# A change to a kernel

A Trainium2 kernel in raw Bass. Each change is traced through the code before it is run; then its result is given, and at the end why.

## The inputs

From the reference program:

~~~python
D_MODEL = 1024
BATCH = 1
SEQ = 1024
DEPTH = 2
CTX_LEN = 256
GRID_W = 64
NORM_EPS = 1e-6
N_MOD = 6
MIX_WIDTH = D_MODEL
SC_WIDTH = MIX_WIDTH // 2
SC_CONV = 3
SC_PAD_LEFT = 1
GLA_HEADS = 4
GLA_VALUE = MIX_WIDTH // 2
GLA_DV = GLA_VALUE // GLA_HEADS
GLA_DK = GLA_DV // 2
GLA_KEY = GLA_HEADS * GLA_DK
GLA_RANK = 16
GLA_TAU = 16.0
GLA_CHUNK = 64
EVEN_SIZES = (SC_WIDTH, SC_WIDTH, SC_WIDTH, GLA_KEY, GLA_VALUE)
EVEN_KV_SIZES = (GLA_KEY, GLA_VALUE, GLA_RANK, GLA_RANK)
EVEN_KV_START = 3 * SC_WIDTH + GLA_KEY + GLA_VALUE
EVEN_IN = EVEN_KV_START + GLA_KEY + GLA_VALUE + 2 * GLA_RANK
EVEN_OUT = SC_WIDTH + GLA_VALUE
LRU_WIDTH = MIX_WIDTH // 2
LRU_HEADS = 4
LRU_HEAD_DIM = LRU_WIDTH // LRU_HEADS
LRU_CONV = 4
LRU_PAD_LEFT = 2
LRU_C = 8.0
SG_WIDTH = MIX_WIDTH // 2
SG_GROUPS = 4
SG_GROUP_DIM = SG_WIDTH // SG_GROUPS
SG_CHUNK = 128
ODD_SIZES = (LRU_WIDTH, LRU_WIDTH, SG_WIDTH, SG_WIDTH)
ODD_IN = 2 * LRU_WIDTH + 2 * SG_WIDTH
N_EXPERTS = 16
~~~

The reference program's inputs, by name, type and shape:

~~~text
x: float32 [1, 1024, 1024]
c: float32 [1, 1024]
ctx: float32 [1, 256, 1024]
c_ctx: float32 [1024]
ada_w: float32 [2, 1024, 6144]
ada_b: float32 [2, 6144]
norm_mix_g: float32 [2, 1024]
norm_ffn_g: float32 [2, 1024]
norm_final_g: float32 [1024]
ev_w_in: float32 [1, 1024, 3104]
ev_conv_w: float32 [1, 3, 512]
ev_conv_b: float32 [1, 512]
ev_decay_up: float32 [1, 2, 16, 256]
ev_decay_b: float32 [1, 2, 256]
ev_norm_g: float32 [1, 512]
ev_w_out: float32 [1, 1024, 1024]
od_w_in: float32 [1, 1024, 2048]
od_conv_w: float32 [1, 4, 512]
od_conv_b: float32 [1, 512]
od_gate_a_w: float32 [1, 2, 4, 128, 128]
od_gate_a_b: float32 [1, 2, 512]
od_gate_x_w: float32 [1, 2, 4, 128, 128]
od_gate_x_b: float32 [1, 2, 512]
od_lambda: float32 [1, 2, 512]
od_sg_norm_g: float32 [1, 512]
od_sg_w: float32 [1, 4, 128, 128]
od_sg_b: float32 [1, 4, 128]
od_w_out: float32 [1, 1024, 1024]
moe_router: float32 [2, 1024, 16]
moe_w_gate: float32 [2, 16, 1024, 1024]
moe_w_up: float32 [2, 16, 1024, 1024]
moe_w_down: float32 [2, 16, 1024, 1024]
~~~

## The kernel

This version passes the check below. Parts that the changes do not touch are left out, as marked.

~~~python
from contextlib import ExitStack
import concourse.bass as bass
from concourse import mybir
F32 = mybir.dt.float32
F32R = mybir.dt.float32r
U32 = mybir.dt.uint32
ALU = mybir.AluOpType
ACT = mybir.ActivationFunctionType
AXX = mybir.AxisListType.X
P = 128
D = 1024
KC = D // P
TL = 8
TC = 2
NT = TL + TC
T = NT * P
LAT = TL * P
CTX = TC * P
BANK = 512
# ... lines 20 to 28 left out
NE = 16
CAPL = 2 * LAT // NE
CAPC = 2 * CTX // NE
UNIT = 2048
WS = 3
EU = 12
E_BG, E_CG, E_XA, E_Q, E_G, E_K, E_V, E_LR = 0, 512, 1024, 1536, 1792, 2304, 2560, 3072
# ... lines 36 to 44 left out
def build(nc, I, out, upto=99, dbg=None):
    ctx = ExitStack()
    with ctx:
# ... lines 48 to 55 left out
        ident = sb("ident", P)
# ... lines 57 to 85 left out
        R_C, R_Cr = sb_twice("R_C", KC * T)
# ... lines 87 to 108 left out
        vln = R_M[:, 9216:13312].rearrange("p (t n) -> p t n", t=TL)
# ... lines 110 to 112 left out
        cat1 = R_C[:, 0:8192].rearrange("p (k t) -> p k t", k=KC)
        gatew = R_C[:, 8192:10240].rearrange("p (m j) -> p m j", m=16)
        affT = R_M[:, 14336:15360]
        raw = [R_M[:, UNIT * s:UNIT * (s + 1)] for s in range(7)] + [R_H[:, 0:UNIT]]
# ... lines 117 to 120 left out
        xT = [R_C[:, 1280 * i:1280 * (i + 1)].rearrange("p (k c) -> p k c", k=KC) for i in range(2)]
        hidT = R_C[:, 2560:3840].rearrange("p (k c) -> p k c", k=KC)
        xlo = [R_Cr[:, 1280 * i:1280 * (i + 1)].rearrange("p (k c) -> p k c", k=KC) for i in range(2)]
        hidlo = R_Cr[:, 2560:3840].rearrange("p (k c) -> p k c", k=KC)
        xg = R_C[:, 3840:4864]
        xgc = R_C[:, 4864:5888]
        tmc = R_C[:, 5888:6400]
        silx = R_C[:, 6400:6912]
        hidc = R_C[:, 6912:7424]
        outc = R_C[:, 7424:8448]
# ... lines 131 to 136 stand in the diff
            return ps[:, 3 * s:3 * s + 3, :].rearrange("p b n -> p (b n)")[:, 0:n]
        xres = nc.dram_tensor("xres", [T, D], F32).ap()
        xnd = nc.dram_tensor("xnd", [T, D], F32).ap()
        x_rows = I["x"].rearrange("b t d -> (b t) d")
        c_rows = I["ctx"].rearrange("b t d -> (b t) d")
        def tok_tile(src_lat, src_ctx, t):
            return src_lat[t * P:(t + 1) * P, :] if t < TL else src_ctx[(t - TL) * P:(t - TL + 1) * P, :]
        ev_in = I["ev_w_in"].rearrange("l (k p) n -> (l p) k n", p=P)
        od_in = I["od_w_in"].rearrange("l (k p) n -> (l p) k n", p=P)
        def ada_unit(l, g, k):
            return ("ada", l, g, k), I["ada_w"][l, k * P:(k + 1) * P, g * 2048:(g + 1) * 2048]
        def col_unit(name, src, col):
# ... lines 149 to 162 stand in the diff
            slot_of.append(slot)
        index = {key: i for i, (key, _) in enumerate(stream)}
        n_in_slot = [slot_of[:i + 1].count(slot_of[i]) for i in range(len(stream))]
        before = [max([j for j in range(i) if slot_of[j] == slot_of[i]], default=None) for i in range(len(stream))]
        assert slot_of[index[("v0",)]] + 1 == slot_of[index[("v1",)]]
# ... lines 168 to 179 left out
        jobs = even_jobs + odd_jobs
        n_even_jobs = len(even_jobs)
        emptied = {"act": [0], "dve": [0]}
        for j in jobs:
            for e in emptied:
                emptied[e].append(emptied[e][-1] + (j[3] == e))
        job_at = {j[:2] + (i >= n_even_jobs,): i for i, j in enumerate(jobs)}
        norm0 = {"mix0": 0, "ffn0": NT, "mix1": 2 * NT, "ffn1": 3 * NT, "final": 3 * NT + TL}
        def sems(names):
            return [sem(n) for n in names.split()]
# ... lines 190 to 195 stand in the diff
        s_xl = sems("s_xl0 s_xl1")
        s_ss, s_sq, s_xn, s_tp, s_hd, s_ha = sems("s_ss s_sq s_xn s_tp s_hd s_ha")
        s_job, s_ja, s_jd, s_vm, s_ve = sems("s_job s_ja s_jd s_vm s_ve")
        s_dx, s_dl, s_eb, s_qk = sems("s_dx s_dl s_eb s_qk")
        s_kt, s_kc, s_up, s_tst, s_sin = sems("s_kt s_kc s_up s_tst s_sin")
        s_at, s_am, s_o, s_osq, s_ms, s_rs, s_of = sems("s_at s_am s_o s_osq s_ms s_rs s_of")
        s_wo = sems("s_wo0 s_wo1")
        s_y, s_x1, s_ob = sems("s_y s_x1 s_ob")
        s_dsc, s_cv, s_sw, s_cat, s_sge, s_lru = sems("s_dsc s_cv s_sw s_cat s_sge s_lru")
        s_el = [sem(f"s_el{i}") for i in range(8)]
        s_hi, s_lo, s_mm, s_txh, s_txl = sems("s_hi s_lo s_mm s_txh s_txl")
        s_gd, s_gdc, s_gi, s_gic, s_si, s_sic = sems("s_gd s_gdc s_gi s_gic s_si s_sic")
        s_tx, s_txd, s_txa, s_sil, s_hid, s_hidc = sems("s_tx s_txd s_txa s_sil s_hid s_hidc")
        s_c1, s_c2, s_c3, s_c4, s_c5, s_c6, s_c7 = sems("s_c1 s_c2 s_c3 s_c4 s_c5 s_c6 s_c7")
        s_th, s_thd, s_tha, s_eo, s_eoc, s_sc, s_scc = sems("s_th s_thd s_tha s_eo s_eoc s_sc s_scc")
        s_gw, s_sgt, s_sgc, s_xc, s_vg, s_vn, s_vs, s_vq = sems("s_gw s_sgt s_sgc s_xc s_vg s_vn s_vs s_vq")
        s_sg, s_lc, s_le, s_lv, s_lq, s_l1, s_l2 = sems("s_sg s_lc s_le s_lv s_lq s_l1 s_l2")
        s_gf, s_fin = sems("s_gf s_fin")
        s_xst, s_nst = sems("s_xst0 s_xst1"), sem("s_nst")
        s_lg, s_mx, s_ex, s_af, s_aft, s_afc = sems("s_lg s_mx s_ex s_af s_aft s_afc")
        s_tk, s_tkt, s_idx, s_rt = sems("s_tk s_tkt s_idx s_rt")
# ... lines 217 to 238 left out
        for n in range(norm0["final"] + TL):
            xl_count[n] = n // 2 + 1
        stored = [n for n in range(norm0["final"] + TL)
# ... lines 242 to 247 left out
        unit_jobs = {}
        for i, (key, _) in enumerate(stream):
            if key[0] == "ada":
                n_ada += 1
                used_when.append((s_used, n_ada))
            elif key[0] in ("v0", "v1"):
                used_when.append((s_vm, NT))
            elif key[0] in ("w0", "w1"):
                used_when.append((s_vm, NT + TL))
            else:
                kind, half = ("k", 0) if key[0] in "kq" else (key[0][:-1], int(key[0][-1]))
                kind = key[0] if key[0] in "kq" else kind
                unit_jobs[i] = [job_at[(kind, 2 * half + h, i >= n_even)] for h in range(2)]
                used_when.append((s_job, unit_jobs[i][1] + 1))
        SPLIT = [(0, BANK), (BANK, BANK), (2 * BANK, T - 2 * BANK)]
        def cols(c0, n):
            return bass.ts(c0, n)
        def unit_in(pe, i):
            pe.wait_ge(s_load[slot_of[i]], 16 * n_in_slot[i])
# ... lines 267 to 273 stand in the diff
                                ring[slot_of[i]][:, q * BANK:(q + 1) * BANK], start=(k == 0), stop=(k == KC - 1))
            ins.then_inc(s_used, 1)
        def ada_rows(pe, a):
            pe.wait_ge(s_adar, a + 1)
            pe.wait_ge(s_vc, 2) if a == 0 else pe.wait_ge(s_adac, a)
            for j in range(4):
                ins = pe.transpose(ps[:, 7, j * P:(j + 1) * P], rowtmp[:, j * P:(j + 1) * P], ident[:, :])
            ins.then_inc(s_adat, 1)
        def before_mixer(n):
# ... lines 283 to 288 stand in the diff
                pe.wait_ge(s_hd, last + 1)
                pe.wait_ge(s_ha, last + 1)
            for k in range(KC):
                ins = pe.transpose(ps[:, bank + k // 4, (k % 4) * P:(k % 4 + 1) * P], normed(n)[:, k * P:(k + 1) * P],
                                   ident[:, :])
# ... lines 294 to 300 left out
        def job(pe, j, i, half):
            n = jobs[j][2]
            banks_free(pe, j)
            unit_in(pe, i)
            w = ring[slot_of[i]].rearrange("p (k n) -> p k n", k=KC)
            for c0, cn in SPLIT:
                if c0 >= n:
                    break
                for k in range(KC):
                    ins = pe.matmul(wide(j % 2, n)[:, c0:c0 + cn], w[:, k, half * P:(half + 1) * P],
                                    hT[:, k, c0:c0 + cn], start=(k == 0), stop=(k == KC - 1))
            ins.then_inc(s_job, 1)
        def v_tile(pe, t, unit):
            v2 = R_W[:, UNIT * slot_of[unit]:UNIT * slot_of[unit] + 2 * UNIT].rearrange(
# ... lines 315 to 320 left out
        def pe_start(pe):
# ... lines 322 to 324 left out
            pe.transpose(ps[:, 7, P:P + 96], adab_row[0:96, :], ident[0:96, 0:96]).then_inc(s_vt, 1)
# ... lines 326 to 328 left out
            ada_rows(pe, 0)
            for t in range(NT):
                norm_transposes(pe, t, 2 * (t % 2), t - 2 if t >= 2 else None)
        def pe_even(pe):
# ... lines 333 to 341 left out
            for half in range(2):
                job(pe, j, index[("k",)], half)
# ... lines 344 to 351 left out
            unit_in(pe, index[("v0",)])
            unit_in(pe, index[("v1",)])
            pe.wait_ge(s_adar, 1)
            pe.wait_ge(s_adac, 1)
            for t in range(NT):
# ... lines 357 to 374 stand in the diff
            for p in range(2):
                pe.wait_ge(s_qk, p + 1)
                for g in range(5):
# ... lines 378 to 383 left out
                    for q in range(4):
                        t, r = 2 * g + q // 2, q % 2
                        ins = pe.transpose(ps[:, n % 2, q * P:(q + 1) * P], BX[:, 2 * r + p, t * P:(t + 1) * P],
                                           ident[:, :])
# ... lines 388 to 417 left out
                def outputs(g):
# ... lines 419 to 437 left out
                    ins.then_inc(s_o, 1)
# ... lines 439 to 463 left out
        def pe_wout(pe, l):
# ... lines 465 to 473 left out
            else:
                pe.wait_ge(s_cat, 1)
                pe.wait_ge(s_sge, TL)
                pe.wait_ge(s_ja, emptied["act"][len(jobs)])
            src = cat if l == 0 else cat1
            for i in range(nt + 3):
                if i < nt:
                    if i >= 2:
                        pe.wait_ge(s_x1, r0 + i - 1)
                    for c in range(2):
                        for k in range(KC):
                            ins = pe.matmul(ps[:, 4 + 2 * (i % 2) + c, :], src[:, k, i * P:(i + 1) * P],
                                            wout[:, k, c * BANK:(c + 1) * BANK], start=(k == 0), stop=(k == KC - 1))
                    ins.then_inc(s_y, 1)
# ... lines 488 to 501 left out
                if i >= 3:
                    t = i - 3
                    pe.wait_ge(s_af, r0 + t + 1)
                    if t >= 1:
# ... lines 506 to 511 stand in the diff
        def act_root(act, n):
            b = n % 2
# ... lines 514 to 516 left out
        def columns(l, w, k, t):
            c = 0 if t < TL else 1
# ... lines 519 to 536 left out
        def dve_norm(dve, own, n):
            b = n % 2
            dve.wait_ge(s_sq, n + 1)
            own.do(nc.vector.reciprocal(st[:, 4 * b + 2:4 * b + 3], st[:, 4 * b + 1:4 * b + 2]))
# ... lines 541 to 548 stand in the diff
            if a == 0:
                dve.wait_ge(s_zero, 2)
# ... lines 551 to 561 stand in the diff
            dve.wait_ge(s_adac, a + 1)
            if g in (0, 2):
                w_, blk, v0 = (0, 8, VEC["mix_g"]) if g == 0 else (1, 32, VEC["ffn_g"])
                s3 = scg[:, :].rearrange("p (m w) -> p m w", w=2)
                i0 = (l * 2 + w_) * KC
                for w in range(2):
                    ins = nc.vector.scalar_tensor_tensor(out=s3[:, i0:i0 + KC, w],
                                                         in0=m3[:, 48 * l + blk:48 * l + blk + KC, w], scalar=1.0,
                                                         in1=vcol[:, v0 + l * KC:v0 + (l + 1) * KC],
                                                         op0=ALU.add, op1=ALU.mult)
                ins.then_inc(s_scg, 1)
        def act_even_job(act, own, j):
            kind, b, n, who = jobs[j]
            act.wait_ge(s_job, j + 1)
            w = wide(j % 2, n)
            if kind == "lr":
                ins = nc.scalar.copy(lrT[0:32, :], w[0:32, :])
            elif kind == "k":
                ins = nc.scalar.copy(kT[:, b, :], w)
            elif kind == "q":
                ins = nc.scalar.mul(qT[:, b, :], w, DK ** -0.5)
            elif kind == "g":
                ins = nc.scalar.activation(cat[:, 4 + b, :], w, ACT.Silu)
            elif kind == "cg":
                if b >= 2:
                    act.wait_ge(s_cv, b - 1)
                ins = nc.scalar.copy(TMP[b % 2], w)
# ... lines 589 to 611 left out
        def dve_even_job(dve, own, j):
            kind, b, n, who = jobs[j]
            dve.wait_ge(s_job, j + 1)
            w = wide(j % 2, n)
            if kind == "bg":
                dve.wait_ge(s_cv, b + 1)
                nc.vector.tensor_tensor(cat[:, b, :], cat[:, b, :], w, ALU.mult).then_inc(s_jd, 1)
                return
            p = TMP[b % 2]
            dve.wait_ge(s_ja, emptied["act"][job_at[("cg", b, False)] + 1])
            nc.vector.tensor_tensor(p, p, w, ALU.mult).then_inc(s_jd, 1)
            dve.wait_ge(s_jd, emptied["dve"][j + 1])
            w0 = VEC["ev_conv_w"] + b
            tap = [vcol[:, w0 + 4 * i:w0 + 4 * i + 1] for i in range(3)]
            o = cat[:, b, :]
            own.do(nc.vector.tensor_scalar(o, p, tap[1], vcol[:, VEC["ev_conv_b"] + b:VEC["ev_conv_b"] + b + 1],
                                           ALU.mult, ALU.add))
            for src, dst in (((0, GRID - 1), (1, GRID)), ((1, GRID), (0, GRID - 1))):
                tp = tap[0] if dst[0] == 1 else tap[2]
                p3 = p[:, 0:LAT].rearrange("p (r x) -> p r x", x=GRID)[:, :, src[0]:src[1]]
                o3 = o[:, 0:LAT].rearrange("p (r x) -> p r x", x=GRID)[:, :, dst[0]:dst[1]]
                nc.vector.scalar_tensor_tensor(out=o3, in0=p3, scalar=tp, in1=o3, op0=ALU.mult, op1=ALU.add)
                s0, d0 = (0, 1) if dst[0] == 1 else (1, 0)
                pc, oc = p[:, LAT + s0:LAT + s0 + CTX - 1], o[:, LAT + d0:LAT + d0 + CTX - 1]
                ins = nc.vector.scalar_tensor_tensor(out=oc, in0=pc, scalar=tp, in1=oc, op0=ALU.mult, op1=ALU.add)
                own.mark(ins) if dst[0] != 1 else own.do(ins)
            ins2 = nc.vector.engine_nop() if False else None
            dve.wait_ge(s_dv, own.n)
            dve.sem_inc(s_cv, 1)
# ... lines 641 to 662 left out
        def act_gla(act, own):
            act_exps(act, 0)
            act_exps(act, 1)
            for p in range(2):
# ... lines 667 to 679 left out
                def squares(g):
                    n = 5 * p + g
                    act.wait_ge(s_o, n + 1)
# ... lines 683 to 700 left out
        def dve_gla(dve, own):
# ... lines 702 to 705 left out
            for p in range(2):
# ... lines 707 to 725 left out
                def mask_scores(g):
                    n = 5 * p + g
                    dve.wait_ge(s_at, n + 1)
                    if n >= 2:
                        dve.wait_ge(s_o, n - 1)
# ... lines 731 to 772 left out
        def act_gates(act, l):
            for m, (row, _, _) in enumerate(gate_rows(l)):
                n0 = (0 if l == 0 else 4) + m
                act.wait_ge(s_bcp, KC * (n0 + 1))
                nc.scalar.copy(bc[:, row * D:(row + 1) * D], ps[:, 0:2, :].rearrange("p b n -> p (b n)")).then_inc(s_bc, 1)
        def dve_wout(dve, own, l):
# ... lines 779 to 782 left out
            if l == 0:
                dve.wait_ge(s_o, 10)
            own.do(nc.vector.memset(affT[0:ne, :], -1.0))
            for i in range(nt + 3):
                if i < nt:
                    n = n0 + i
                    dve.wait_ge(s_y, r0 + i + 1)
# ... lines 790 to 793 left out
                    nc.vector.tensor_tensor(XB[n % 2], XB[n % 2], y, ALU.add).then_inc(s_x1, 1)
# ... lines 795 to 809 left out
                if i >= 3:
                    t = i - 3
                    dve.wait_ge(s_aft, r0 + t + 1)
                    dst = affT[0:NE, t * P:(t + 1) * P] if t < TL else affT[32:48, (t - TL) * P:(t - TL + 1) * P]
# ... lines 814 to 822 left out
            dve.wait_ge(s_tkt, l + 1)
            nc.vector.tensor_copy(icolT[:, 0:NE], ps[:, 3, 0:NE])
# ... lines 825 to 830 stand in the diff
            for i in range(nt + 3):
                if 1 <= i <= nt:
                    act_blocks(act, n0 + i - 1, l, 1, i - 1, 0)
                if i < nt:
                    n = n0 + i
                    act.wait_ge(s_x1, r0 + i + 1)
# ... lines 837 to 840 left out
                if 2 <= i <= nt + 1:
                    t, b, s0 = i - 2, 16 + 4 * (i % 2), 32 * (i % 2)
                    act.wait_ge(s_mx, r0 + t + 1)
                    if t >= 2:
# ... lines 845 to 856 stand in the diff
                sp.wait_ge(s_of, 10)
            else:
                sp.wait_ge(s_job, len(jobs))
                sp.wait_ge(s_vm, NT + TL)
                sp.dma_start(wout[:, 0:6, :], w[:, 0:6, :]).then_inc(s_wo[0], 16)
# ... lines 862 to 867 stand in the diff
                    if i >= 2:
                        sp.wait_ge(s_xst[n % 2], 16 * xst_count[n - 2])
                        sp.wait_ge(s_xn, n - 1)
                    elif l == 1:
                        sp.wait_ge(s_xn, n0)
                    sp.dma_start(XB[n % 2], tok_tile(sl, sc_, i)).then_inc(s_xl[n % 2], 16)
                if i >= 1:
                    t, n = i - 1, n0 + i - 1
                    sp.wait_ge(s_x1, r0 + t + 1)
# ... lines 877 to 882 stand in the diff
        def act_square(act, n):
            if not before_mixer(n):
                act.wait_ge(s_tp, n)
            squares = R_C[:, 3 * D:4 * D] if before_mixer(n) else XN
            nc.scalar.activation(squares, XB[n % 2], ACT.Square, accum_out=st[:, 4 * (n % 2):4 * (n % 2) + 1]).then_inc(s_ss, 1)
        def first_unit(l, m, e, odd):
            if isinstance(e, int) and e == 0 and m < 2:
                return 12 * NE * l + 4 * m, 4 * m
            if isinstance(e, int) and e == NE - 1 and m == 2:
                return 12 * NE * (l + 1) - 4, 4
            return 12 * NE * l + 12 * e + (-4, 0, 16)[m], (0 if odd else 4, 4 if odd else 0, 4 if odd else 0)[m]
        def loads_before(l, m, e2, odd):
            if isinstance(e2, int) and e2 == 0 and not odd and m < 2:
                return 24 * l
            if isinstance(e2, int) and e2 == NE // 2 - 1 and odd and m == 2:
                return 24 * l + 23
            return 24 * l + 3 * e2 + (((-1, 0, 2), (1, 1, 3))[odd][m])
        def matrix_order(e2, odd, l):
            e = 2 * e2 + odd
            steps = [] if isinstance(e, int) and e == NE else [(0, e, e2, odd), (1, e, e2, odd)]
            if not (isinstance(e, int) and e == 0):
                steps.append((2, e - 1, e2 if odd else e2 - 1, 1 - odd))
            return steps
        def moe_steps(eng, step):
# ... lines 907 to 910 left out
                step(e2, 1)
            step(NE // 2 - 1, 0)
# ... lines 913 to 931 stand in the diff
                            sp.wait_ge(s_mm, u + j - 7)
                        else:
                            sp.wait_ge(s_lo, u + j - 7)
                    src = w[m][(n0 + e) * 4 + j] if isinstance(e, int) else \
                        w[m][bass.ds((n0 + e) * 4 + j, 1)].rearrange("a p k n -> p (a k) n")
                    sp.dma_start(raw[slot + j].rearrange("p (k n) -> p k n", k=2), src).then_inc(s_el[slot + j], 16)
# ... lines 938 to 942 left out
        def pe_moe(pe, l):
            n0 = NE * l
            C = CAPC if l == 0 else 0
            def unit(m, e, e2, odd, j, full, lo, hi, bank, cbank, context_free=lambda: None):
                u, slot = first_unit(l, m, e, odd)
# ... lines 948 to 950 left out
                for kk in range(2):
                    k = 2 * j + kk
                    for c in range(2):
                        o, cs = ps[:, bank + c, :], slice(c * BANK, (c + 1) * BANK)
# ... lines 955 to 957 left out
                if C:
                    w = raw[slot + j].rearrange("p (k n) -> p k n", k=2)
# ... lines 960 to 981 left out
            def step(e2, odd):
# ... lines 983 to 1017 left out
                for k in range(KC):
                    ins = pe.transpose(ps[:, 2 + k // 4, (k % 4) * P:(k % 4 + 1) * P], hid[:, k * P:(k + 1) * P],
                                       ident[:, :])
                if C:
                    pe.wait_ge(s_const, N_CONST)
                    pe.wait_ge(s_hidc, n + 1)
                    for k in range(4):
# ... lines 1025 to 1030 stand in the diff
                pe.wait_ge(s_c6, n0 + NE - 1)
                pe.wait_ge(s_c7, n0 + NE - 1)
            pe.wait_ge(s_eo, n0 + NE - 1)
            down(NE - 1, NE // 2 - 1, 1, lambda: None)
        def act_moe(act, l):
            n0 = NE * l
            C = CAPC if l == 0 else 0
            def high(m, e, e2, odd, j):
                u, slot = first_unit(l, m, e, odd)
                act.wait_ge(s_el[slot + j], 16 * (loads_before(l, m, e2, odd) + 1))
                if not (isinstance(u, int) and u + j < 4):
                    act.wait_ge(s_mm, u + j - 3)
                nc.scalar.copy(whi[j], raw[slot + j]).then_inc(s_hi, 1)
# ... lines 1044 to 1051 left out
            def token_high(n, par):
                act.wait_ge(s_txa, n + 1)
                act.wait_ge(s_txd, n + 1)
                nc.scalar.copy(xhi[par], xT[par][:, :, 0:P]).then_inc(s_txh, 1)
# ... lines 1056 to 1063 left out
            def step(e2, odd):
# ... lines 1065 to 1082 left out
                if C:
                    if not first:
                        act.wait_ge(s_hidc, n)
                    nc.scalar.copy(tmc[0:2 * C, :], ps[64:128, 6, :]).then_inc(s_c1, 1)
# ... lines 1087 to 1095 left out
                if C:
                    act.wait_ge(s_mm, units_done(l, 1, e))
                    nc.scalar.copy(tmc[0:2 * C, :], ps[64:128, 7, :]).then_inc(s_c4, 1)
# ... lines 1099 to 1105 left out
                nc.scalar.copy(hidh, ps[:, 2:4, :].rearrange("p b (k t) -> p (b k) t", k=4)).then_inc(s_tha, 1)
            if l == 0:
# ... lines 1108 to 1113 stand in the diff
            token_columns(n0, 0)
            token_high(n0, 0)
# ... lines 1116 to 1119 left out
        def dve_moe(dve, l):
            n0 = NE * l
            C = CAPC if l == 0 else 0
            def low(m, e, e2, odd, j):
                u, slot = first_unit(l, m, e, odd)
                dve.wait_ge(s_hi, u + j + 1)
                nc.vector.tensor_tensor(wlo[j], raw[slot + j], whi[j], ALU.subtract).then_inc(s_lo, 1)
            def token_columns(n, par):
# ... lines 1128 to 1133 left out
                for k in range(KC if C else 0):
                    sc_, sh_ = columns(l, 1, k, TL)
# ... lines 1136 to 1164 left out
            def step(e2, odd):
# ... lines 1166 to 1207 left out
                if C:
                    src = ps[:, 7, 0:8 * C].rearrange("p (k h t) -> p h k t", k=4, h=2)
# ... lines 1210 to 1215 left out
            else:
                dve.wait_ge(s_xst[1], 16 * (NT // 2 + TL // 2))
                dve.wait_ge(s_nst, 16 * (NT + TL))
# ... lines 1219 to 1225 left out
        def pool_moe(pool, l):
            n0 = NE * l
            C = CAPC if l == 0 else 0
# ... lines 1229 to 1268 left out
            pool.wait_ge(s_nst, 16 * (NT if l == 0 else NT + TL))
            for b in range(2):
                pool.wait_ge(s_xst[b], 16 * (NT // 2 if l == 0 else NT // 2 + TL // 2))
# ... lines 1272 to 1282 left out
        def sp_final(sp):
# ... lines 1284 to 1286 left out
            sp.dma_start(bc[:, 0:D], I["norm_final_g"].partition_broadcast(P)).then_inc(s_gf, 16)
# ... lines 1288 to 1314 left out
        def pe_odd(pe):
# ... lines 1316 to 1347 left out
            pe.wait_ge(s_vn, TL)
            for t in range(TL):
                if t >= 2:
                    pe.wait_ge(s_sge, t - 1)
# ... lines 1352 to 1356 left out
        def act_odd(act, own):
# ... lines 1358 to 1367 left out
            nc.scalar.copy(sgwT.rearrange("p g n -> p (g n)"), ps[:, 7, :]).then_inc(s_sgc, 1)
            j = n_even_jobs
            for kind, b in odd_order:
# ... lines 1371 to 1381 left out
                if kind == "xb":
                    nc.scalar.copy(TMP[b], w).then_inc(s_ja, 1)
                elif kind in ("gb", "u"):
                    nc.scalar.activation(cat1[:, b + (4 if kind == "u" else 0), :], w, ACT.Gelu_apprx_tanh).then_inc(s_ja, 1)
                else:
# ... lines 1387 to 1389 left out
                    if b >= 1:
                        act.wait_ge(s_lru, b)
# ... lines 1392 to 1403 left out
        def dve_odd(dve, own):
# ... lines 1405 to 1411 left out
            for kind, b in odd_order:
# ... lines 1413 to 1446 left out
                elif kind == "gx":
# ... lines 1448 to 1458 left out
                    if d == 0:
                        own.do(nc.vector.tensor_tensor_scan(h[:, LAT:T], TMP[0][:, LAT:T], TMP[1][:, LAT:T], 0.0,
                                                            ALU.mult, ALU.add))
                        nc.vector.tensor_tensor_scan(HL[:, c, :], TMP[0][:, 0:LAT], TMP[1][:, 0:LAT], h[:, T - 1:T],
                                                     ALU.mult, ALU.add).then_inc(s_lru, 1)
                    else:
# ... lines 1465 to 1470 left out
                        nc.vector.tensor_tensor(HL[:, c, :], HL[:, c, :], h[:, 0:LAT], ALU.add).then_inc(s_lru, 1)
                j += 1
            dve.wait_ge(s_lru, 8)
            dve.wait_ge(s_ja, emptied["act"][len(jobs)])
# ... lines 1475 to 1477 left out
            for t in range(TL):
# ... lines 1479 to 1486 left out
                nc.vector.tensor_tensor(o, o, ps[:, 6 + t % 2, :].rearrange("p (g t) -> p g t", g=4),
                                        ALU.mult).then_inc(s_sge, 1)
# ... lines 1489 to 1515 left out
        def _(sp):
            def load_unit(i):
                if before[i] is not None:
                    sp.wait_ge(*used_when[before[i]])
                dst = ring[slot_of[i]]
                if stream[i][0][0] != "ada":
                    dst = dst.rearrange("p (k n) -> p k n", k=KC)
                sp.dma_start(dst, stream[i][1]).then_inc(s_load[slot_of[i]], 16)
# ... lines 1524 to 1527 left out
            for name, src, rows in small:
                sp.dma_start(vrow[VEC[name]:VEC[name] + rows, :],
                             flat(src).rearrange("(r n) -> r n", n=P)).then_inc(s_small, 16)
            sp.dma_start(adab_row[0:96, :], flat(I["ada_b"]).rearrange("(r n) -> r n", n=P)).then_inc(s_small, 16)
            for i in range(3):
                load_unit(i)
            load_x(0, 0, x_rows, c_rows)
            load_x(1, 1, x_rows, c_rows)
            for i in range(3, 8):
                load_unit(i)
            sp.dma_start(wlr[:, :].rearrange("p (k n) -> p k n", k=KC), ev_in[:, :, E_LR:E_LR + 2 * RANK]).then_inc(s_sw, 16)
            sp.wait_ge(s_zero, 1)
            for d in range(2):
                sp.dma_start(decup[RANK * d:RANK * (d + 1), 256 * d:256 * (d + 1)], I["ev_decay_up"][0, d]).then_inc(s_sw, 16)
            for t in range(2, NT):
                load_x(t, t, x_rows, c_rows)
            for i in range(8, n_even):
# ... lines 1545 to 1555 stand in the diff
                sp.wait_ge(s_scc, 16 * NE)
                for t in range(4):
                    load_x(norm0["mix1"] + t, t, xres, xres[LAT:T, :])
                sp.dma_start(gatew[:, 0:8, :], I["od_gate_a_w"].rearrange("l d h i j -> i (l d h) j")).then_inc(s_gw, 16)
                sp.dma_start(gatew[:, 8:16, :], I["od_gate_x_w"].rearrange("l d h i j -> i (l d h) j")).then_inc(s_gw, 16)
                sp.dma_start(sgw, I["od_sg_w"].rearrange("l g i j -> i (l g) j")).then_inc(s_gw, 16)
# ... lines 1562 to 1568 stand in the diff
                sp_moe(sp, 1)
                sp_final(sp)
            if dbg is not None:
                dbg(nc, sp, dict(hT=hT, R_H=R_H, R_C=R_C, R_M=R_M, R_W=R_W, modc=modc, scg=scg, vcol=vcol, tkv=tkv,
# ... lines 1573 to 1575 left out
        def _(pe):
            pe_start(pe)
            if upto >= 3:
                pe_even(pe)
            if upto >= 4:
                pe_gla(pe)
                pe_wout(pe, 0)
            if upto >= 5:
                pe_moe(pe, 0)
            if upto >= 6:
                pe_odd(pe)
                pe_wout(pe, 1)
            if upto >= 7:
                pe_moe(pe, 1)
        @block.scalar
        def _(act):
# ... lines 1592 to 1594 left out
            for w, name in enumerate(("c", "c_ctx")):
# ... lines 1596 to 1609 left out
            if upto >= 3:
                for j in range(n_even_jobs):
                    if jobs[j][3] == "act":
                        act_even_job(act, own, j)
                    elif jobs[j][0] == "dec":
                        act_decay(act, own, jobs[j][1])
            if upto >= 4:
                act_gla(act, own)
                act_wout(act, own, 0)
            if upto >= 5:
                act_moe(act, 0)
            if upto >= 6:
                act_odd(act, own)
                act_wout(act, own, 1)
            if upto >= 7:
# ... lines 1625 to 1627 left out
        def _(dve):
# ... lines 1629 to 1637 left out
            dve.wait_ge(s_l2, 1)
            own.do(nc.vector.tensor_tensor(lruc[:, 0:8], lruc[:, 0:8], lruc[:, 8:16], ALU.add))
# ... lines 1640 to 1646 stand in the diff
                    dve_norm(dve, own, t)
                if t >= 1:
                    dve_blocks(dve, t - 1, 0, 0, t - 1, 2 * ((t - 1) % 2))
            if upto >= 3:
# ... lines 1651 to 1653 left out
                        dve_decay_out(dve, own, pd - 1)
                dve_decay_out(dve, own, 3)
# ... lines 1656 to 1670 stand in the diff
            if upto >= 5:
                dve_moe(dve, 0)
            if upto >= 6:
                dve_odd(dve, own)
                dve_wout(dve, own, 1)
            if upto >= 7:
                dve_moe(dve, 1)
                dve_final(dve, own)
_INS = ["x", "c", "ctx", "c_ctx", "ada_w", "ada_b", "norm_mix_g", "norm_ffn_g", "norm_final_g",
# ... lines 1680 to 1682 left out
        "moe_router", "moe_w_gate", "moe_w_up", "moe_w_down"]
# ... lines 1684 to 1696 left out
~~~

## The check

Each version is built for the chip and then run in the instruction-level simulator with its race detector on. The run must end, and the outputs must be finite and agree with the reference within bounds. A version can fail by a data race, a semaphore race, a deadlock, NaN or inf, wrong values, a read of memory that it has not written, or a refusal by the build. The simulator fills memory that was never written with NaN and refuses most reads of bytes that still belong to an earlier tile. The race detector takes semaphore waits and drains, with what follows from them, as order. Queue order serves between TensorE's matmuls and transposes, except in the row-tile case below; on another engine it does not order a compute instruction's write after an earlier compute instruction's read, whatever the distance. It also counts as data races, when nothing orders them, two engines on one PSUM bank and 32-partition quadrant, reads included; two matmuls from different row tiles of one tiling mode into one bank and quadrant; and two Pool instructions in which different Q7 cores both read or both write the same 16 partitions, the cores being counted from each operand's start partition. A wait on an engine's compute instruction covers its earlier compute instructions. Most reads of SBUF or PSUM bytes last written under another tensor's name are refused, padding included.

## Change 1, to the kernel above

~~~diff
--- before.py
+++ after.py
@@ -131,6 +131,8 @@
         tkv = R_C[:, 9472:9600]
         tki = R_C[:, 9600:9728].bitcast(U32)
         tmo = R_C[:, 8448:9472]
+        late_rows = [R_C[:, 5888 + BANK * i:5888 + BANK * (i + 1)] for i in range(2)]
+        late_cols = [R_C[:, 7424 + BANK * i:7424 + BANK * (i + 1)] for i in range(2)]
         sil, hid, eout = XB[0], XB[1], XN
         ps = ctx.enter_context(nc.psum_tensor("ps", [P, 8, BANK], F32))
         def wide(s, n):
@@ -149,14 +151,39 @@
             return (name,), src[:, :, col:col + 256]
         stream = [ada_unit(0, 0, k) for k in range(KC)]
         stream += [col_unit("k", ev_in, E_K), col_unit("v0", ev_in, E_V), col_unit("v1", ev_in, E_V + 256)]
-        rest_ada = [ada_unit(l, g, k) for l, g in ((0, 1), (0, 2), (1, 0), (1, 1), (1, 2)) for k in range(KC)]
-        gaps = [("q", E_Q), ("g0", E_G), ("g1", E_G + 256)] + \
+        slot_of = [i % WS for i in range(len(stream))]
+        gap_ada = [ada_unit(l, g, k) for l, g in ((0, 1), (0, 2), (1, 0)) for k in range(KC)]
+        proj = [("q", E_Q), ("g0", E_G), ("g1", E_G + 256)] + \
                [(f"{n}{h}", c + 256 * h) for h in range(2) for n, c in (("cg", E_CG), ("xa", E_XA), ("bg", E_BG))]
-        for i, (name, col) in enumerate(gaps):
+        even_order, slot, job_no, rows_due = [], (slot_of[-1] + 1) % WS, 7, None
+        for name, col in proj:
+            unit_no = len(stream)
             stream.append(col_unit(name, ev_in, col))
-            stream += rest_ada[len(rest_ada) * i // len(gaps):len(rest_ada) * (i + 1) // len(gaps)]
+            slot_of.append(slot)
+            for half in range(2):
+                even_order.append(("job", job_no, unit_no, half))
+                job_no += 1
+                if rows_due is not None:
+                    even_order.append(("rows", rows_due))
+                    rows_due = None
+                for beside in ((1, 2), (1,))[half]:
+                    if gap_ada:
+                        key = gap_ada[0][0]
+                        even_order.append(("ada", len(stream)))
+                        stream.append(gap_ada.pop(0))
+                        slot_of.append((slot + beside) % WS)
+                        if key[3] == KC - 1:
+                            rows_due = 3 * key[1] + key[2]
+                            even_order.append(("copy", rows_due))
+            slot = (slot + 2) % WS
+        assert not gap_ada and rows_due is None
         n_even = len(stream)
-        slot_of = [i % WS for i in range(n_even)]
+        LATE = (4, 5)
+        for l, g in ((1, 1), (1, 2)):
+            for k in range(KC):
+                slot_of.append(len(stream) % WS)
+                stream.append(ada_unit(l, g, k))
+        n_late = len(stream)
         for name, col, slot in (("xb0", O_XB, 2), ("xb1", O_XB + 256, 0), ("w0", O_V, 0), ("w1", O_V + 256, 1),
                                 ("gb0", O_GB, 2), ("gb1", O_GB + 256, 2), ("u0", O_U, 0), ("u1", O_U + 256, 1)):
             stream.append(col_unit(name, od_in, col))
@@ -190,6 +217,7 @@
         s_const, s_zero, s_small = sems("s_const s_zero s_small")
         s_load = [sem(f"s_load{i}") for i in range(WS)]
         s_used, s_vt, s_vc, s_silc = sems("s_used s_vt s_vc s_silc")
+        s_adlr, s_adlt, s_adlc = sems("s_adlr s_adlt s_adlc")
         s_adar, s_adat, s_adac, s_scg = sems("s_adar s_adat s_adac s_scg")
         s_diag, s_bcp, s_bc = sems("s_diag s_bcp s_bc")
         s_dv, s_ac, s_po = sems("s_dv s_ac s_po")
@@ -267,7 +295,9 @@
         def ada(pe, i):
             _, l, g, k = stream[i][0]
             if k == 0 and 3 * l + g > 0:
-                pe.wait_ge(s_adar, 3 * l + g)
+                pe.wait_ge(s_adar, min(3 * l + g, 4))
+                if 3 * l + g > LATE[0]:
+                    pe.wait_ge(s_adlr, 3 * l + g - LATE[0])
             unit_in(pe, i)
             for q in range(4):
                 ins = pe.matmul(ps[32 * q:32 * q + 2, 6, :], silc[:, 2 * k:2 * k + 2],
@@ -283,6 +313,25 @@
             return n < norm0["ffn0"] or norm0["mix1"] <= n < norm0["ffn1"]
         def normed(n):
             return R_C[:, D * (1 + n % 2):D * (2 + n % 2)] if before_mixer(n) else XN
+        def pe_late_ada(pe):
+            pe.wait_ge(s_x1, NT)
+            for a in LATE:
+                for i in range(n_even + (a - 4) * KC, n_even + (a - 3) * KC):
+                    ada(pe, i)
+                pe.wait_ge(s_adlr, a - 3)
+                for j in range(4):
+                    ins = pe.transpose(ps[:, 7 - 2 * (a - 4), j * P:(j + 1) * P],
+                                       late_rows[a - 4][:, j * P:(j + 1) * P], ident[:, :])
+                ins.then_inc(s_adlt, 1)
+        def act_late_ada(act):
+            act.wait_ge(s_y, NT)
+            for a in LATE:
+                act.wait_ge(s_used, KC * (a + 1))
+                for q in range(4):
+                    ins = nc.scalar.copy(late_rows[a - 4][32 * q:32 * q + 2, :], ps[32 * q:32 * q + 2, 6, :])
+                ins.then_inc(s_adlr, 1)
+                act.wait_ge(s_adlt, a - 3)
+                nc.scalar.copy(late_cols[a - 4], ps[:, 7 - 2 * (a - 4), :]).then_inc(s_adlc, 1)
         def norm_transposes(pe, n, bank, last):
             pe.wait_ge(s_xn, n + 1)
             if last is not None:
@@ -357,18 +406,17 @@
                 if t >= 2:
                     pe.wait_ge(s_ve, t - 1)
                 v_tile(pe, t, index[("v0",)])
-            for i in range(index[("q",)], n_even):
-                key = stream[i][0]
-                if key[0] == "ada":
-                    if key[1:] == (0, 1, 0):
+            for what, *at in even_order:
+                if what == "ada":
+                    if stream[at[0]][0][1:] == (0, 1, 0):
                         pe.wait_ge(s_ve, NT)
-                    ada(pe, i)
-                    if key[3] == KC - 1:
-                        ada_rows(pe, 3 * key[1] + key[2])
-                else:
-                    for half in range(2):
-                        job(pe, j, i, half)
-                        j += 1
+                    ada(pe, at[0])
+                elif what == "rows":
+                    ada_rows(pe, at[0])
+                elif what == "job":
+                    assert j == at[0]
+                    job(pe, *at)
+                    j += 1
             assert j == n_even_jobs
         order = [[16, 17, 18, 19] + list(range(16)), [19, 18, 17, 16] + list(range(15, -1, -1))]
         def pe_gla(pe):
@@ -506,6 +554,8 @@
                         pe.wait_ge(s_afc, r0 + t)
                     pe.transpose(ps[0:NE, 3, 0:P], sm[:, 32 * (t % 2):32 * (t % 2) + NE], ident[:, :]).then_inc(s_aft, 1)
             ne = 48 if l == 0 else NE
+            if l == 0:
+                pe_late_ada(pe)
             pe.wait_ge(s_tk, l + 1)
             pe.transpose(ps[:, 2, 0:ne], tkv[0:ne, :], ident[0:ne, 0:ne])
             pe.transpose(ps[:, 3, 0:ne], tkf[0:ne, :], ident[0:ne, 0:ne]).then_inc(s_tkt, 1)
@@ -541,8 +591,7 @@
             if before_mixer(n) and n >= 2:
                 dve.wait_ge(s_tp, n - 1)
             nc.vector.tensor_scalar(normed(n), XB[b], st[:, 4 * b + 2:4 * b + 3], None, ALU.mult).then_inc(s_xn, 1)
-        def dve_ada(dve, own, a):
-            l, g = divmod(a, 3)
+        def dve_ada_rows(dve, a):
             dve.wait_ge(s_used, KC * (a + 1))
             if a >= 1:
                 dve.wait_ge(s_adat, a)
@@ -551,11 +600,18 @@
             for q in range(4):
                 ins = nc.vector.tensor_copy(rowtmp[32 * q:32 * q + 2, :], ps[32 * q:32 * q + 2, 6, :])
             ins.then_inc(s_adar, 1)
-            dve.wait_ge(s_adat, a + 1)
+        def dve_ada_columns(dve, a):
+            l, g = divmod(a, 3)
+            if a in LATE:
+                dve.wait_ge(s_adlc, a - 3)
+                columns_ = late_cols[a - 4]
+            else:
+                dve.wait_ge(s_adat, a + 1)
+                columns_ = ps[:, 7, :]
             m3 = modc[:, :].rearrange("p (m w) -> p m w", w=2)
             m0 = 48 * l + 16 * g
             for w in range(2):
-                src = ps[:, 7, :].rearrange("p (j q r) -> p r q j", j=4, q=4)[:, w]
+                src = columns_.rearrange("p (j q r) -> p r q j", j=4, q=4)[:, w]
                 ins = nc.vector.tensor_tensor(m3[:, m0:m0 + 16, w].rearrange("p (q j) -> p q j", q=4), src,
                                               adab[:, m0:m0 + 16].rearrange("p (q j) -> p q j", q=4), ALU.add)
             ins.then_inc(s_adac, 1)
@@ -825,6 +881,9 @@
             if l == 0:
                 nc.vector.tensor_scalar(icolT[0:CAPC, 32:48], ps[0:CAPC, 3, 32:48], float(LAT), None, ALU.add)
             nc.vector.tensor_copy(gcolT[:, 0:ne], ps[:, 2, 0:ne]).then_inc(s_idx, 1)
+            if l == 0:
+                for a in LATE:
+                    dve_ada_columns(dve, a)
         def act_wout(act, own, l):
             nt, n0, r0 = (NT, norm0["ffn0"], 0) if l == 0 else (TL, norm0["ffn1"], NT)
             act_gates(act, l)
@@ -845,12 +904,14 @@
                         act.wait_ge(s_aft, r0 + t - 1)
                     nc.scalar.activation(sm[:, s0:s0 + NE], ps[:, 2, 0:NE], ACT.Exp, bias=st[:, b + 1:b + 2],
                                          accum_out=st[:, b + 2:b + 3]).then_inc(s_ex, 1)
+            if l == 0:
+                act_late_ada(act)
         def sp_wout(sp, l):
             nt, n0, r0 = (NT, norm0["ffn0"], 0) if l == 0 else (TL, norm0["ffn1"], NT)
             w = (I["ev_w_out"] if l == 0 else I["od_w_out"]).rearrange("l (k p) n -> (l p) k n", p=P)
             if l == 0:
                 sp.wait_ge(s_job, n_even_jobs)
-                sp.wait_ge(s_used, 6 * KC)
+                sp.wait_ge(s_used, 4 * KC)
                 sp.dma_start(wout[:, 0:6, :], w[:, 0:6, :]).then_inc(s_wo[0], 16)
                 sp.wait_ge(s_qk, 2)
                 sp.dma_start(wout[:, 6:8, :], w[:, 6:8, :]).then_inc(s_wo[1], 16)
@@ -862,6 +923,8 @@
                 sp.wait_ge(s_lru, 8)
                 sp.dma_start(wout[:, 6:8, :], w[:, 6:8, :]).then_inc(s_wo[1], 16)
             sl, sc_ = (x_rows, c_rows) if l == 0 else (xres, xres)
+            if l == 1:
+                sp.wait_ge(s_sge, TL)
             for i in range(nt + 1):
                 if i < nt:
                     n = n0 + i
@@ -877,6 +940,8 @@
                     sp.dma_start(xres[t * P:(t + 1) * P, :], XB[n % 2]).then_inc(s_xst[n % 2], 16)
                     sp.wait_ge(s_xn, n + 1)
                     sp.dma_start(xnd[t * P:(t + 1) * P, :], XN).then_inc(s_nst, 16)
+                if 1 <= i <= 7:
+                    load_first_unit(sp, l, i - 1)
                 if i == 0:
                     sp.dma_start(router[:, :].rearrange("p (k e) -> p k e", e=NE),
                                  I["moe_router"][l].rearrange("(k p) e -> p k e", p=P)).then_inc(s_rt, 16)
@@ -913,19 +978,19 @@
             step(NE // 2 - 1, 1)
         def units_done(l, m, e):
             return first_unit(l, m, e, 0)[0] + 4
+        def load_first_unit(sp, l, u):
+            w = (I["moe_w_gate"], I["moe_w_up"])[u // 4].rearrange("l e (j k p) n -> (l e j) p k n", j=4, p=P)
+            sp.dma_start(raw[u].rearrange("p (k n) -> p k n", k=2), w[4 * NE * l + u % 4]).then_inc(s_el[u], 16)
         def sp_moe(sp, l):
             n0 = NE * l
             w = [I[x].rearrange("l e (j k p) n -> (l e j) p k n", j=4, p=P)
                  for x in ("moe_w_gate", "moe_w_up", "moe_w_down")]
-            if l == 0:
-                sp.wait_ge(s_o, 10)
-            else:
-                sp.wait_ge(s_sge, TL)
-                sp.wait_ge(s_lru, 8)
             def load(m, e, e2, odd):
                 u, slot = first_unit(l, m, e, odd)
                 for j in range(4):
-                    if isinstance(u, int) and u == 12 * NE * l + 4 and j == 3:
+                    if isinstance(u, int) and u + j < 12 * NE * l + 7:
+                        continue
+                    if isinstance(u, int) and u + j == 12 * NE * l + 7:
                         sp.wait_ge(s_lg, NT if l == 0 else NT + TL)
                     if not (isinstance(u, int) and u < 12 * NE * l + 8):
                         if l == 0:
@@ -1025,6 +1090,8 @@
                         ins = pe.transpose(ps[:, 7, k * 2 * C:(k + 1) * 2 * C], hidc[0:2 * C, k * P:(k + 1) * P],
                                            ident[0:2 * C, 0:2 * C])
                 ins.then_inc(s_th, 1)
+            if l == 0:
+                pe.wait_ge(s_adlc, 2)
             token_columns(n0)
             moe_steps(pe, step)
             if C:
@@ -1108,6 +1175,8 @@
                 act.wait_ge(s_xst[0], 16 * (NT // 2))
             else:
                 act.wait_ge(s_xst[0], 16 * (NT // 2 + TL // 2))
+            if l == 0:
+                act.wait_ge(s_used, 6 * KC)
             act.wait_ge(s_lg, NT if l == 0 else NT + TL)
             for j in range(3):
                 high(0, 0, 0, 0, j)
@@ -1545,11 +1614,15 @@
                 load_unit(i)
             if upto >= 4:
                 sp_wout(sp, 0)
+            if upto >= 4:
+                sp.wait_ge(s_y, NT)
+                for i in range(n_even, n_late):
+                    load_unit(i)
             if upto >= 5:
                 sp_moe(sp, 0)
             if upto >= 6:
                 sp.wait_ge(s_mm, 12 * NE)
-                for i in range(n_even, n_even + 3):
+                for i in range(n_late, n_late + 3):
                     if i != index[("w0",)]:
                         load_unit(i)
                 sp.wait_ge(s_sc, 16 * NE)
@@ -1562,7 +1635,7 @@
                 sp.dma_start(sgb, I["od_sg_b"].rearrange("l g i -> (l g) i").partition_broadcast(P)).then_inc(s_gw, 16)
                 for t in range(4, NT):
                     load_x(norm0["mix1"] + t, t, xres, xres[LAT:T, :])
-                for i in range(n_even + 2, len(stream)):
+                for i in range(n_late + 2, len(stream)):
                     load_unit(i)
                 sp_wout(sp, 1)
             if upto >= 7:
@@ -1640,7 +1713,8 @@
             nc.vector.tensor_scalar(lruc[:, 16:24], lruc[:, 0:8], -LRU_C, None, ALU.mult)
             nc.vector.tensor_scalar(lruc[:, 0:8], lruc[:, 0:8], LRU_C, None, ALU.mult).then_inc(s_lc, 1)
             dve_norm(dve, own, 0)
-            dve_ada(dve, own, 0)
+            dve_ada_rows(dve, 0)
+            dve_ada_columns(dve, 0)
             dve.wait_ge(s_scg, 1)
             for t in range(NT + 1):
                 if 1 <= t < NT:
@@ -1656,15 +1730,13 @@
                 for t in range(NT):
                     dve.wait_ge(s_vm, t + 1)
                     nc.vector.tensor_copy(vtok[:, t, :], ps[:, 6 + t % 2, :]).then_inc(s_ve, 1)
-                for i in range(index[("q",)], n_even):
-                    key = stream[i][0]
-                    if key[0] == "ada":
-                        if key[3] == KC - 1:
-                            dve_ada(dve, own, 3 * key[1] + key[2])
-                    else:
-                        for j in unit_jobs[i]:
-                            if jobs[j][3] == "dve":
-                                dve_even_job(dve, own, j)
+                for what, *at in even_order:
+                    if what == "copy":
+                        dve_ada_rows(dve, at[0])
+                    elif what == "rows":
+                        dve_ada_columns(dve, at[0])
+                    elif what == "job" and jobs[at[0]][3] == "dve":
+                        dve_even_job(dve, own, at[0])
             if upto >= 4:
                 dve_gla(dve, own)
                 dve_wout(dve, own, 0)
~~~

### Trace

1. Hunks in order.
- `late_rows` = R_C 5888:6912, `late_cols` = R_C 7424:8448.
- The stream is rebuilt. 9 projections and 24 gap ada units get `slot_of` and `even_order`; 16 late ada units run from `n_even` to `n_late`.
- New semaphores `s_adlr`, `s_adlt`, `s_adlc`.
- `ada` waits change.
- `pe_late_ada` and `act_late_ada` are new, on PSUM banks 6, 7, 5.
- PE and DVE walk `even_order`; `dve_ada` is split into rows and columns.
- Late ada is called at the tail of PE, DVE and ACT wout 0.
- SP's wout wait goes from `6 * KC` to `4 * KC`, and an `s_sge` wait is added for l=1.
- `load_first_unit` fills raw[0..6] inside wout; `sp_moe` skips those and drops its two opening waits.
- `pe_moe` waits `s_adlc` 2; `act_moe` waits `s_used` 48.
- SP loads the late units after `s_y` NT; odd ranges start at `n_late`.

2. Slots. The first 11 units take i % 3: k is unit 8 in slot 2, v0 slot 0, v1 slot 1. So `slot` = 2. q is unit 11, slot 2; beside it ada 12 slot 0, 13 slot 1, 14 slot 0. g0 is 15 in slot 1, then 16 slot 2, 17 slot 0, 18 slot 2; g1 is 19 in slot 0. Can SP block on a use that PE reaches later? Load 16 waits for q's second half, and PE runs q half 1 before ada 16. Load 14 waits for ada 12, load 15 for ada 13, load 19 for ada 17. Each earlier use precedes the new unit's use in `even_order`, so no cycle. v0 and v1 stay at slots 0 and 1 for the assert.

3. Counts. Three ada per projection exhaust 24 at projection 7. Unit 8 of a group comes at the 8th, 16th and 24th ada: half 0 of g1, half 0 of bg0 (first), half 1 of xa1. `rows` follows the next job each time; the 24th is closed by bg1 half 0, so the assert holds. `n_even` = 11+9+24 = 44 and `n_late` = 60. PE ada order equals stream order, so `s_used` reaches 32 before wout. Job numbering starts at 7; lr, two k and four dec (`dve_decay_out(dve, own, 3)` ends them) would give 7, though the job list itself is left out.

4. Tightest place: bg0 half 0, ada 16, `copy` 2, ada 17, half 1, `rows` 2. Ada 17 has k=0 of a=3 and waits `s_adar` 3, before rows 2 is transposed. DVE does the bg0 job, then `dve_ada_rows(2)`, waiting `s_used` 24 and `s_adat` 2; both were given by earlier PE work. It then gives `s_adar` 3. PE continues, and rows 2 needs `s_adac` 2, given by columns 1 at the earlier `rows`. DVE columns 2 waits `s_adat` 3, which PE reaches without a later DVE step. Bank 6 is overwritten only after the `s_adar` wait, and bank 7 only after `s_adac`. This closes.

5. PE late ada. `pe.wait_ge(s_x1, NT)` follows DVE's reads of all `y` tiles, so banks 4 to 7 are free. For a=4 the wait is `s_adar` min(4,4)=4, which is the total now made. For a=5 it adds `s_adlr` 1, given after ACT's bank 6 copies. PE then waits `s_adlr` 1 and 2 before its transposes, in bank 7 and bank 5. ACT waits `s_used` 40 and 48; 32+8 and 32+16 agree. ACT copies bank 7 while PE may run a=5 in bank 6: different banks. Bank 5 is never rewritten before `pe.wait_ge(s_adlc, 2)`, since the top-k transposes use banks 2 and 3.

6. Does the transpose read unwritten rows? `late_rows` gets only partitions 32q and 32q+1, but the transpose takes all 128. The rest holds the mixer output, if `cat` is a view of R_C; its definition is left out, while 8 x 1280 matches R_C and `cat1` is R_C. Leftover finite rows go to other output columns, and `"p (j q r) -> p r q j"` with w 0 and 1 uses only r=0,1. ACT writes after `s_y` NT, when PE has finished reading `src`. tkv, tki and tmo start at 8448, clear of `late_cols`. No fault is shown.

7. Reuse of the late areas. tmc and silx lie over `late_rows`. ACT itself waited `s_adlt`; DVE waited `s_adlc`, which follows that. outc lies over `late_cols`; DVE reads it in `dve_ada_columns` and waits `s_adac` on those reads before `dve_moe`. The DVE operands are `late_cols` and `adab`, both full-partition SBUF, which is legal; other gate columns of modc and scg are written than layer 0 reads.

8. Ring. SP waits `s_y` NT before loading over wout's first 6144 columns. Late slots are 44%3=2, 0, 1 and so on; each load waits `used_when[before[i]]`, so one semaphore never has two loads in flight. The Trainium skill warns of a shared semaphore for DMAs in flight; this wait answers it. Does SP reach these loads? `sp_wout` waits on x1, xn and store counts only, none needing late ada. ACT's first `whi` copy follows `act.wait_ge(s_used, 6 * KC)`. xb0 takes slot 2 after unit 59, and `n_late + 2` is w0; both fit.

9. Early expert loads. i=1..7 loads u=0..6, with row `4*NE*l + u%4`: 0 to 3 gate, 0 to 2 up. The skip `u + j < 12*NE*l + 7` matches, and unit 7 (R_H) still waits `s_lg`. `s_el` counts stay 16 each. Layer 0 safety: the removed `s_o` 10 wait has a successor, because SP waited `s_x1` 1 first, and DVE waited `s_o` 10 before it; `s_of` 10 is waited too. affT at 14336 is outside raw[0..6]. Layer 1: `sp.wait_ge(s_sge, TL)` and the retained `s_lru` 8 stand in for the removed pair. vln ends with the s_sge work. Other tenants of R_M are in left-out lines, but the old wait set already treated these as free at those counts.

10. Could a hidden wait need the moved results sooner? `s_adac` 5 and 6 and the last `s_scg` now come at the end of `dve_wout(0)`. Layer 0's gate and feed-forward columns come from a=1 and 2, and mix1 from a=3. A left-out wait for 6 in layer 0 ahead of the late ada would hang; no printed line holds one.

11. Correcting step 3 slightly: `s_job` order is unchanged since `assert j == at[0]` would stop a bad base at build; nothing printed contradicts 7.

12. Weighing: no printed fault. The riskiest new access is ACT's write to `late_rows` over mixer output, closed by `act.wait_ge(s_y, NT)`; next, the raw loads during wout, closed by `s_x1` and `s_sge`. The residual risk is a hidden wait or alias. The forecast is a pass.

Verdict before the run: it passes the check (chance of passing: 77 in 100).

### Result

The version passed the check.

## Why change 1 passed

A near version failed with a data race:

~~~text
PsumBankConflict: PSUM bank conflict (core 0): PE WRITE(ps) and the earlier Activation READ(ps) both use PSUM bank 5, partitions 0-31, and nothing orders them: the earlier instruction is Activation instruction #293 and engine PE is only synchronized with Activation instructions through #292.
Prior Instruction I-7849 : ACT TensorCopy wait:S[s_adlt]>=2 out=[dt.float32@R_C_set+7936:[[10240, 128], [1, 512]]] in=[dt.float32@ps_set+2560:[[4096, 128], [1, 512]]]  update:S[s_adlc]++1
[cut]
~~~

From that version to this one:

~~~diff
--- before.py
+++ after.py
@@ -1091,4 +1091,6 @@
                                            ident[0:2 * C, 0:2 * C])
                 ins.then_inc(s_th, 1)
+            if l == 0:
+                pe.wait_ge(s_adlc, 2)
             token_columns(n0)
             moe_steps(pe, step)
~~~

The place where the near version breaks is the reuse of PSUM bank 5. For a=5, `pe_late_ada` transposes into `7 - 2 * (a - 4)`, which is bank 5. ACT reads it in `nc.scalar.copy(late_cols[a - 4], ps[:, 7 - 2 * (a - 4), :]).then_inc(s_adlc, 1)`.

PE's last wait on ACT in that function is `pe.wait_ge(s_adlr, a - 3)`. It covers ACT's copies into `late_rows`, but not the column copy that follows the transposes. The top-k transposes use banks 2 and 3 and wait only on `s_tk`, whose increment is in left-out lines. DVE first waits for `s_adlc` in `dve_ada_columns`, after `s_idx`. `pe.wait_ge(s_adlc, 2)` before `token_columns(n0)` closes this: two increments mean both column reads are finished.

The near version lacks exactly that wait. Its message names the ACT copy `I-7849`, from `ps_set+2560` (5 x 512, bank 5) to `R_C_set+7936`, updating `s_adlc`, and says PE knows ACT only through #292, one short. The message does not identify the PE write; it is likely in the MoE part.

The rule comes from the message, and the Trainium skill's PSUM page agrees: TensorE writing a bank and quadrant while ScalarE reads it is a collision.

The trace in hindsight. The forecast was right. Step 5 decided it: it put the second late transpose in bank 5 and named `pe.wait_ge(s_adlc, 2)` as the line before its reuse, the very line whose removal raced. Two statements are false, without effect on the forecast. Step 1 says that `sp_moe` drops two opening waits, but the diff removes three: `s_o` 10 for layer 0, and `s_sge` TL and `s_lru` 8 for layer 1. Step 8 says that `sp_wout` waits on x1, xn and store counts only, but for layer 0 it also waits on `s_job`, `s_used` 32, `s_qk` and `s_of`; none of these needs the late ada either. Step 12 ranked the `late_rows` write as riskiest; the near run shows the bank 5 wait as a line that is needed.

Steps 3, 6, 9 and 10 rested partly on left-out lines: the job list, the definition of `cat`, other tenants of R_M, and possible hidden waits. The pass settles these doubts for the simulator; a chip was not run.

To carry over. When work moved into a phase borrows a PSUM bank that another engine evacuates, check that the producer waits on that engine's last read, not just on an earlier copy, before the next phase writes the bank.
